# A change to a kernel

A Trainium2 kernel in raw Bass. Each change is traced through the code before it is run; then its result is given, and at the end why.

## The inputs

From the reference program:

~~~python
D_MODEL = 1024
BATCH = 1
SEQ = 256
DEPTH = 1
POOL_WIDTH = D_MODEL // 2
POOL_WINDOWS = (2, 4, 8, 16)
POOL_GROUPS = len(POOL_WINDOWS)
POOL_GROUP_DIM = POOL_WIDTH // POOL_GROUPS
HEAD_DIM = 64
ATTN_WIDTH = D_MODEL - POOL_WIDTH
ATTN_HEADS = ATTN_WIDTH // HEAD_DIM
MIX_WIDTH = POOL_WIDTH + ATTN_WIDTH
MOBA_BLOCK = 256
MOBA_TOPK = 3
Q_CHUNK = 128
ROPE_THETA = 10000.0
MEM_LEN = 256
XATTN_HEADS = 4
XATTN_HEAD_DIM = D_MODEL // XATTN_HEADS
D_FF = 2816
CONV_WIDTH = 3
EPS = 1e-6
GRID_W = 64
CTX_LEN = 256
N_HEADS = 6
QK_NOPE_DIM = 128
QK_ROPE_DIM = 64
V_HEAD_DIM = 128
Q_LORA_RANK = 384
KV_LORA_RANK = 256
MLA_WIDTH = N_HEADS * V_HEAD_DIM
FOURIER_GROUPS = 4
FOURIER_GROUP_DIM = 64
FOURIER_WIDTH = FOURIER_GROUPS * FOURIER_GROUP_DIM
MIX_WIDTH_2 = MLA_WIDTH + FOURIER_WIDTH
IN_PROJ_WIDTH = FOURIER_WIDTH + Q_LORA_RANK + KV_LORA_RANK + QK_ROPE_DIM
ROPE_BASE = 10000.0
Q_BLOCK = 128
N_EXPERTS = 32
TOP_K = 4
D_FF_2 = 1024
SWIGLU_LIMIT = 7.0
RMS_EPS = 1e-6
def setup_inputs(seed=0):
    out = dict(first_inputs(seed))
    for name, value in second_inputs(seed + 1).items():
        if name != "x":
            out[name + "_2"] = value
    return out
def setup_inputs(seed=0):
    import zlib
    import numpy as np
    out = dict(_drawn_inputs(seed))
    spreads = {}
    factors = {'q_norm_g': 2.785,
     'norm_xattn_g': 3.32,
     'xq_norm_g': 3.2,
     'conv_b': 4.195,
     'b_mod_2': 2.775,
     'norm_attn_pre_2': 3.139,
     'norm_attn_post_2': 3.244,
     'norm_ffn_post_2': 5.172,
     'norm_q_lat_2': 7.01,
     'norm_kv_lat_2': 5.187,
     'b_router_2': 3.148,
     'b_gate_2': 8.0,
     'b_up_2': 8.0,
     'b_down_2': 8.0}
    for name, (base, spread) in spreads.items():
        noise = np.random.default_rng([zlib.crc32(name.encode()), seed]).standard_normal(out[name].shape)
        drawn = base * np.exp(spread * noise) if base else spread * noise
        out[name] = __import__('jax').numpy.asarray(drawn.astype(out[name].dtype))
    for name, factor in factors.items():
        out[name] = (out[name] * factor).astype(out[name].dtype)
    return out
~~~

## The kernel

This version passes the check below. Parts that the changes do not touch are left out, as marked.

~~~python
import concourse.bass as bass
import numpy as np
from concourse import mybir
from contextlib import ExitStack
D, T, P = 1024, 256, 128
DC = D // P
RING = 12
TILES = 16
HEADS, HEAD = 8, 64
XHEADS, XHEAD = 4, 256
FF = 2816
FF_CHUNKS = FF // P
# ... lines 13 to 16 left out
PART = 4
# ... lines 18 to 72 left out
NUMBER = {name: n for n, name in enumerate(PRODUCTS)}
# ... lines 74 to 119 left out
def build_program(nc, input_in, mem_in, ctx_in, front_w, gate_w, up_w, down_w, table_in,
# ... lines 121 to 126 left out
    with stack:
# ... lines 128 to 132 left out
        first = sb("residual", [P, PARAM_N + DC * T])
# ... lines 134 to 138 left out
        SQ = sb("squares", [P, DC, T])
# ... lines 140 to 205 left out
        gate_n, up_n = flat(SQ, 0), flat(SQ, 2)
        gate_f, up_f = gate_n, up_n
# ... lines 208 to 249 left out
        bank = [stack.enter_context(nc.psum_tensor(f"bank{i}", [P, 512], F32)) for i in range(8)]
        total = bank[0:4]
        bank_gate, bank_up, bank_down, bank_turn = bank[4:8]
        logits_of = [bank_gate[:, t * P:(t + 1) * P] for t in range(2)]
        shift_at = bank_gate[:, 2 * P:2 * P + 2]
        turned_of = [bank_up[:, t * EXPERTS:(t + 1) * EXPERTS] for t in range(2)]
        rank_of_half = [bank_up[:, (2 + t) * EXPERTS:(3 + t) * EXPERTS] for t in range(2)]
        counts_at = bank_gate[:, 288:288 + EXPERTS]
        shift_row_at = bank_up[:, 5 * EXPERTS:6 * EXPERTS]
# ... lines 259 to 320 left out
        s_xs = sem("tokens_ready")
# ... lines 322 to 324 left out
        s_gate_b = sem("gate_biased")
        s_gate_f = sem("gate_clamped")
        s_up_n = sem("up_read")
        s_up_t = sem("up_turned")
        s_up_b = sem("up_biased")
# ... lines 330 to 334 left out
        s_gtev = sem("weights_turned_ready")
# ... lines 336 to 397 left out
        def _(sp):
# ... lines 399 to 419 left out
            for n in range(1, FRONT):
                if n >= RING:
                    before = n - RING
                    if STREAM[before] is None:
# ... lines 424 to 444 left out
            def pair_at(at, w, e, p):
# ... lines 446 to 457 left out
            def load_opening(places):
                for at in places[::2]:
                    w, place, c = opening[at]
                    pair_at(at, w, expert_at(place), c // 2)
            load_opening(range(RING - 4))
            for i, at in enumerate(STASHED):
# ... lines 464 to 484 left out
            def load_place(place, now, before, held=None):
                for part, (w, e) in enumerate(((gate_w, now), (up_w, now), (down_w, before))):
                    for p in range(2):
# ... lines 488 to 492 left out
                        elif at not in STASHED and at not in LATE:
                            pair_at(at, w, e, p)
                    if held is not None and part == 0:
# ... lines 496 to 498 left out
            def load_places(first, end, beside):
                with sp.Fori(first, end) as at:
                    now, before = ordered(at), ordered(at - 1)
                    for part, (w, e) in enumerate(((gate_w, now), (up_w, now), (down_w, before))):
# ... lines 503 to 531 left out
            with sp.If(n > 0):
                with sp.Fori(0, n) as i:
                    e = sp.value_load(extra_e[0:1, bass.ds(i, 1)], min_val=0, max_val=EXPERTS - 1)
                    for part, w in enumerate((gate_w, up_w, down_w)):
# ... lines 536 to 590 left out
        def _(pe):
# ... lines 592 to 632 left out
            def sum_modulation(r, to):
                pe.wait_ge(s_row_of, 1)
                pe.wait_ge(s_mod, mod_steps((r + 1) * DC))
                for q in range(4):
                    for v, part in enumerate(mod_sum[r]):
# ... lines 638 to 680 left out
            for i, name in enumerate(("qs0", "qs1", "ks0", "ks1")):
# ... lines 682 to 1036 left out
                        mm = pe.transpose(o[:, c * P:(c + 1) * P], XTOK[:, t, at:at + P], ident)
                    end(mm)
            def router_product(t):
                pe.wait_ge(s_rg, 1)
                for c in range(DC):
                    if c % 4 == 0:
                        read(pe, f"yt{2 * t + c // 4}")
                    q = c % 4
                    mm = pe.matmul(logits_of[t][32 * q:32 * (q + 1), :], router_g[:, c, :],
                                   YT[t][:, c * P:(c + 1) * P], start=(c < 4), stop=(c >= 4))
                mm.then_inc(s_lg, 1)
            def turn_logits(t):
                pe.wait_ge(s_lge, t + 1)
                pe.matmul(turned_of[t], logits_e[:, t * P:(t + 1) * P], const("fold"),
                          start=True, stop=True).then_inc(s_lt, 1)
            end(mix_product(0, begin("w2o0"), range(DC)))
            pe.wait_ge(s_in["wr"], 32)
            for c in range(DC):
                q = c % 4
                mm = pe.matmul(shift_at[32 * q:32 * (q + 1), :], router_w[:, c, :], mod[:, 3 * DC + c, :],
                               start=(c < 4), stop=(c >= 4))
            mm.then_inc(s_shift, 1)
            end(mix_product(1, begin("w2o1"), range(DC)))
            pe.wait_ge(s_shift_w, 1)
            pe.matmul(shift_row_at, shift_wide, const("fold"), start=True, stop=True).then_inc(s_shift, 1)
            end(mix_product(2, begin("w2o2"), range(DC)))
            turn_rows(0)
            o = begin("w2o3")
            mix_product(3, o, range(0, 2))
            router_product(0)
            mix_product(3, o, range(2, 3))
            turn_logits(0)
            mix_product(3, o, range(3, 6))
            pe.wait_ge(s_choice, 1)
            pe.matmul(rank_of_half[0], const("before"), picked[:, 0, :], start=True,
                      stop=True).then_inc(s_rk, 1)
            end(mix_product(3, o, range(6, DC)))
            def gather_half(t, half):
                to = (bank_down, bank_turn)[half]
                for c in range(4):
                    at = (4 * half + c) * P
                    mm = pe.matmul(to[:, c * P:(c + 1) * P], XTOK[:, t, at:at + P], PICK[:, t, :],
                                   start=(t == 0 and c == 0), stop=(t == 1), skip_group_check=True)
                return mm
            pe.wait_ge(s_pick0, 1)
            gather_half(0, 0)
            gather_half(0, 1)
            turn_rows(1)
            router_product(1)
            keep_warm(2, slot_bank("gt"))
            turn_logits(1)
            keep_warm(6, slot_bank("gt"))
            pe.wait_ge(s_choice, 2)
            pe.matmul(rank_of_half[1], ones[:, :], picked[:, 0, :], start=True, stop=False)
            pe.matmul(rank_of_half[1], const("before"), picked[:, 1, :], start=False,
                      stop=True).then_inc(s_rk, 1)
            pe.matmul(counts_at, ones[:, :], picked[:, 0, :], start=True, stop=False)
            pe.matmul(counts_at, ones[:, :], picked[:, 1, :], start=False, stop=True).then_inc(s_rk, 1)
            def sum_base():
                pe.wait_ge(s_router, 2)
                o = begin("gt")
                for t in range(2):
                    for q in range(4):
                        mm = pe.matmul(o[32 * q:32 * (q + 1), t * P:(t + 1) * P], gates[:, t, :], ident,
                                       start=True, stop=True)
                end(mm)
                for name in ("w2o3", "yt2", "yt3", "gt"):
                    read(pe, name)
                pe.wait_ge(s_in["moe_tables"], 16)
                for part in range(2):
                    if part:
                        pe.wait_ge(s_base, 4)
                    for t in range(2):
                        for half in range(2):
                            q = 2 * half + part
                            of = slice(32 * q, 32 * (q + 1))
                            mm = pe.matmul(total[2 * t + half][:, part * T:(part + 1) * T],
                                           gates_t[of, t * P:(t + 1) * P], b_down[of, :],
                                           start=(part == 0), stop=True, skip_group_check=True)
                            if part == 0:
# ... lines 1117 to 1123 stand in the diff
                        for t in range(2):
                            at = (4 * half + c) * P
                            mm = pe.matmul(to[:, c * P:(c + 1) * P], XTOK[:, t, at:at + P],
                                           PICK[:, t, :], start=(t == 0), stop=(t == 1))
                    mm.then_inc(s_gath, 1)
            def in_ring(r, moved=None):
                slot = (r + FIRST_SLOT) % RING
                here = 16 * (r // RING + 1)
                if moved is None and r in (RING, RING + 2):
                    pe.wait_ge(refill_here[(r - RING) // 2], 16)
                else:
                    pe.wait_ge(expert_here[slot - slot % 2], here if moved is None else moved + here)
                return ring[:, slot, :]
            def expert_product(to, tokens, chunks, first, turns):
                for c in chunks:
                    at = first + c
                    if turns is None and at in SINGLES:
                        pe.wait_ge(single_here[SINGLES.index(at)], 16)
                        weights = single_slab[SINGLES.index(at)]
                    elif turns is None and at in STASHED:
                        pe.wait_ge(stash_here[at - STASHED.start], 16)
                        weights = stash[at - STASHED.start]
                    elif turns is None and at in LATE:
                        pe.wait_ge(late_here[at - LATE.start], 16)
                        weights = late_slab[at - LATE.start]
                    elif turns is None:
                        weights = in_ring(ring_turn(at))
                    else:
                        weights = in_ring(at, turns * 16)
                    for i in range(2):
                        k = 2 * c + i
                        for half in range(2):
                            mm = pe.matmul(to[half * SLOTS:(half + 1) * SLOTS, :], tokens(k),
                                           weights[:, half * D + i * HALF:half * D + (i + 1) * HALF],
                                           start=(k == 0), stop=(k == DC - 1))
                    mm.then_inc(s_chunk, 1)
            def member(m):
                return lambda k: XS[:, k, m * SLOTS:(m + 1) * SLOTS]
            def activated(b):
                def operand(k):
                    at = (2 * (k % 4) + k // 4) * SLOTS
                    return expert_act[b][:, at:at + SLOTS]
                return operand
            def turn_blocks(of, done):
                for j in range(4):
                    mm = pe.transpose(bank_turn[:, j * P:(j + 1) * P], of[:, j * P:(j + 1) * P], ident)
                mm.then_inc(done, 1)
            def turn_weights():
                for t in range(2):
                    mm = pe.transpose(bank_gate[:, t * P:(t + 1) * P], PICKG[:, t, :], ident)
                mm.then_inc(s_gt, 1)
            def combine(done, extra=False):
                pe.wait_ge(s_down_n, done)
                pe.wait_ge(s_gtev, done)
                for t in range(2):
                    for half in range(2):
                        of = slice(half * SLOTS, (half + 1) * SLOTS)
                        mm = pe.matmul(total[2 * t + half][:, :], GT[of, t * P:(t + 1) * P],
                                       down_n[of, :], start=False, stop=True, skip_group_check=True)
                        if half == 0 and extra:
                            mm.then_inc(s_half_comb, 1)
                    mm.then_inc(s_comb, 1)
            def last_down(half, chunks):
                to = (bank_up, bank_down)[half]
                for c in chunks:
                    slot = (EXPERT_CHUNKS - PART - BESIDE + c + FIRST_SLOT) % RING
                    r = EXPERT_CHUNKS - PART - BESIDE + c
                    if half == 0:
                        pe.wait_ge(expert_here[slot - slot % 2], 16 * (r // RING + 1))
                    else:
                        pe.wait_ge(expert_here[slot - slot % 2 + 1], 16)
                    for i in range(2):
                        at = half * D + i * HALF
                        mm = pe.matmul(to[i * SLOTS:(i + 1) * SLOTS, :], activated(0)(2 * c + i),
                                       ring[:, slot, at:at + HALF], start=(c == 0), stop=(c == PART - 1))
                    if half == 1:
                        mm.then_inc(s_chunk, 1)
                    elif c == PART - 1:
                        mm.then_inc(s_half_down, 1)
            def last_combine(half):
                of = (down_n, gate_n)[half]
                pe.wait_ge((s_down_n, s_half_n)[half], (EXPERTS, 1)[half])
                for t in range(2):
                    pe.matmul(total[2 * t + half][:, :], GT_last[:, t * P:(t + 1) * P], of,
                              start=False, stop=True, skip_group_check=True)\
                        .then_inc((s_half_comb, s_comb)[half], 1)
            def expert(e, m, turns, first, next_pair, here=None, combined=None, later=False, base=False):
                if m == 0:
                    pe.wait_ge(s_xs, here * 2)
                expert_product(bank_gate, member(m), range(4), first, turns)
                if combined is not None:
                    combine(combined)
                if base:
                    sum_base()
                pe.wait_ge(s_up_n, e)
                expert_product(bank_up, member(m), range(2), first + PART, turns)
# ... lines 1220 to 1238 stand in the diff
                else:
                    combine(e)
            pe.wait_ge(s_picked, 1)
            for half in range(2):
                gather_half(1, half).then_inc(s_gath, 1)
            pe.wait_ge(s_counts, 1)
            for c in range(PART):
                pe.wait_ge(s_xs, c + 1)
                expert_product(bank_gate, member(0), range(c, c + 1), 0, None)
            expert_product(bank_up, member(0), range(2), PART, None)
            pe.wait_ge(s_gate_n, 1)
            turn_blocks(gate_n, s_gate_t)
            expert_product(bank_up, member(0), range(2, 4), PART, None)
            pe.wait_ge(s_up_n, 1)
            pe.wait_ge(s_gate_b, 1)
            turn_blocks(up_n, s_up_t)
            def wide_product(banks, tokens, first, turns):
                for c in range(PART):
                    weights = in_ring(ring_turn(first + c))
                    for i in range(2):
                        k = 2 * c + i
                        for half in range(2):
                            mm = pe.matmul(banks[half][:, :], tokens(k),
                                           weights[:, half * D + i * HALF:half * D + (i + 1) * HALF],
                                           start=(k == 0), stop=(k == DC - 1))
                    mm.then_inc(s_chunk, 1)
            def turn_wide(of, banks, done):
                for j in range(DC):
                    mm = pe.transpose(banks[j // 4][:, (j % 4) * P:(j % 4 + 1) * P],
                                      of[:, j * P:(j + 1) * P], ident)
                mm.then_inc(done, 1)
            wide_tokens = lambda k: XS[:, k, :]
            wide_operand = lambda k: wide_act[:, k * P:(k + 1) * P]
            def chunk_of(e):
                return 2 * PART + (e - 1) * ITEM_CHUNKS
            def double_expert(e):
                first, pair_at = chunk_of(e), e // 2
                pe.wait_ge(s_xs, 4 * pair_at + 4)
                pe.wait_ge(s_up_n, e)
                wide_product((bank_gate, bank_up), wide_tokens, first, None)
                pe.wait_ge(s_up_b, e)
                wide_product((bank_down, bank_turn), wide_tokens, first + PART, None)
                pe.wait_ge(s_gate_n, e + 1)
                turn_wide(wide_gate_n, (bank_gate, bank_up), s_gate_t)
                pe.wait_ge(s_up_n, e + 1)
                pe.wait_ge(s_ea, e)
                expert_product(bank_down, activated(1), range(4), first + 2 * PART, None)
                pe.wait_ge(s_weighted, e)
                pe.wait_ge(s_gate_b, e + 1)
# ... lines 1288 to 1294 stand in the diff
                expert_product(bank_gate, member(0), range(4), first, None)
                expert_product(bank_up, member(0), range(2), first + PART, None)
                pe.wait_ge(s_gate_n, e + 1)
                turn_blocks(gate_n, s_gate_t)
                expert_product(bank_up, member(0), range(2, 4), first + PART, None)
                pe.wait_ge(s_weighted, e)
                turn_weights()
                pe.wait_ge(s_up_n, e + 1)
                pe.wait_ge(s_gate_b, e + 1)
                turn_blocks(up_n, s_up_t)
                pe.wait_ge(s_ea, e)
                pe.wait_ge(s_up_b, e + 1)
                wide_product((bank_down, bank_turn), wide_operand, first + 2 * PART, None)
                pe.wait_ge(s_down_n, e)
                pe.wait_ge(s_gtev, e)
                for t in range(2):
                    for half in range(2):
                        mm = pe.matmul(total[2 * t + half][:, :], GT[:, t * P:(t + 1) * P],
                                       wide_down_n[:, half * HALF:(half + 1) * HALF],
                                       start=False, stop=True, skip_group_check=True)
                    mm.then_inc(s_comb, 1)
            for e in (1, 2):
                expert(e, e % 2, None, chunk_of(e), e // 2 + 1 if e % 2 else None, e + 2,
                       e - 1 if e > 1 else None, True, e == 1)
            with pe.Fori(1, AHEAD // 2 - 1) as g:
                expert(g * 2 + 1, 1, g * 2, 2 * PART, g + 1, None, g * 2, True)
                expert(g * 2 + 2, 0, g * 2, 2 * PART + ITEM_CHUNKS, None, g * 2 + 4, g * 2 + 1, True)
            for e in range(AHEAD - 1, AHEAD + 3):
                expert(e, e % 2, None, chunk_of(e), e // 2 + 1 if e % 2 else None, e + 2, e - 1, True)
            with pe.Fori(AHEAD // 2 + 1, DOUBLE // 2 - 1) as g:
                expert(g * 2 + 1, 1, g * 2, 2 * PART - STASH, g + 1, None, g * 2, True)
                expert(g * 2 + 2, 0, g * 2, 2 * PART + ITEM_CHUNKS - STASH, None, g * 2 + 4, g * 2 + 1, True)
            expert(DOUBLE - 1, 1, None, chunk_of(DOUBLE - 1), DOUBLE // 2, None, DOUBLE - 2)
            double_expert(DOUBLE)
            expert_after_double(DOUBLE + 1)
            with pe.Fori(0, (HELD - DOUBLE) // 2 - 1) as g:
                expert(g * 2 + DOUBLE + 2, 1, g * 2 + DOUBLE + 1, 2 * PART - STASH,
                       g + DOUBLE // 2 + 2, None, None, True)
                expert(g * 2 + DOUBLE + 3, 0, g * 2 + DOUBLE + 1, 2 * PART + ITEM_CHUNKS - STASH, None,
                       g * 2 + DOUBLE + 6, g * 2 + DOUBLE + 2)
            expert(HELD, 1, None, chunk_of(HELD), HELD // 2 + 1, None, None, True)
            expert(HELD + 1, 0, None, chunk_of(HELD + 1), None, HELD + 4, HELD)
            with pe.Fori(HELD // 2 + 1, PINNED // 2) as g:
                expert(g * 2, 1, g * 2 - 1, 2 * PART - BESIDE, g + 1, None, None, True)
                expert(g * 2 + 1, 0, g * 2 - 1, 2 * PART + ITEM_CHUNKS - BESIDE, None, g * 2 + 4, g * 2)
            last = EXPERTS - 1
            for e in range(PINNED, last, 2):
                expert(e, 1, None, chunk_of(e), e // 2 + 1, None, None, True)
                if e + 1 < last:
                    expert(e + 1, 0, None, chunk_of(e + 1), None, e + 4, e)
            expert(last, 0, None, chunk_of(last), None, last + 3, last - 1, True)
            pe.wait_ge(s_weighted, EXPERTS)
            turn_weights()
            pe.wait_ge(s_ea, EXPERTS)
            last_down(0, range(2))
            combine(EXPERTS - 1)
            last_down(0, range(2, 4))
            last_down(1, range(4))
            pe.wait_ge(s_gtev, EXPERTS)
            last_combine(0)
            last_combine(1)
            pe.wait_ge(s_router, 3)
            n = pe.value_load(n_extra[0:1, 0:1], min_val=0, max_val=EXTRA_MAX)
            with pe.If(n > 0):
                with pe.Fori(0, n) as i:
                    item = i + EXPERTS
                    pe.wait_ge(s_up_b, item)
                    gather(i + PAIRS, lambda: None)
                    pe.wait_ge(s_xs, i * 4 + 4 * PAIRS + 4)
                    pe.wait_ge(s_gtev, item)
                    expert_product(bank_gate, member(0), range(4), EXPERT_CHUNKS - BESIDE, i)
                    expert_product(bank_up, member(0), range(2), EXPERT_CHUNKS - BESIDE + PART, i)
                    pe.wait_ge(s_gate_n, item + 1)
                    turn_blocks(gate_n, s_gate_t)
                    pe.wait_ge(s_weighted, item + 1)
                    turn_weights()
                    expert_product(bank_up, member(0), range(2, 4), EXPERT_CHUNKS - BESIDE + PART, i)
                    pe.wait_ge(s_up_n, item + 1)
                    pe.wait_ge(s_gate_b, item + 1)
                    turn_blocks(up_n, s_up_t)
                    keep_warm(11, bank_up)
                    pe.wait_ge(s_ea, item + 1)
                    expert_product(bank_down, activated(0), range(4), EXPERT_CHUNKS - BESIDE + 2 * PART, i)
                    keep_warm(3, bank_up)
                    combine(item + 1, True)
            pe.wait_ge(s_gtev, n + EXPERTS)
        @block.scalar
        def _(act):
# ... lines 1383 to 1428 left out
            for i, name in enumerate(("q0", "q1", "k0", "k1")):
# ... lines 1430 to 1437 left out
            for i, name in enumerate(("qs0", "qs1", "ks0", "ks1")):
# ... lines 1439 to 1451 left out
            for i, stage in enumerate(("q0", "q1", "k0", "k1")):
# ... lines 1453 to 1462 left out
            def exps(ranges, unit, at, in_, scale):
                act.wait_ge(s_max, unit + 1)
                for i, (a, b) in enumerate(ranges):
# ... lines 1466 to 1578 left out
            squares(SQ[:, 4:7, :], QL)
            copy_out("xfo", UF[:, :, :], pair(slot_bank("xfo")))
            exchange_halves(KX[:, 7:8, :], KX[:, 2:3, :])
            root("qls", SQ[:, 4, :], slot_bank("qls")[:, 0:T], 1.0 / QLAT)
            for t in range(2):
                copy_out(f"fa{t}", PR[:, t, :], slot_bank(f"fa{t}")[:, :])
            def latent_values(t):
                for half in range(2):
                    copy_out(f"va{t}{half}", V2[:, t, half * 384:(half + 1) * 384],
                             slot_bank(f"va{t}{half}")[:, 0:384])
            def latent_keys(h):
                copy_out(f"kn{h}", KN[:, h, :], slot_bank(f"kn{h}")[:, :])
            def latent_queries(j):
                copy_out(f"qn{j}", QN[:, 2 * j:2 * j + 2, :], pair(slot_bank(f"qn{j}")))
            latent_values(0)
            copy_out("fb", PT[:, 0:2, :], pair(slot_bank("fb")))
            latent_values(1)
            copy_out("fw", MIX[:, 6:8, :], pair(slot_bank("fw")))
            latent_values(2)
            latent_values(3)
            copy_out("qp0", QR[:, 0:2, :], pair(slot_bank("qp0")))
            read(act, "qp0")
            exchange_halves(SQ[:, 5:7, :], QR[:, 0:2, :])
            copy_out("qp1", QR[:, 2, :], slot_bank("qp1")[:, 0:T])
            read(act, "qp1")
            exchange_halves(SQ[:, 7:8, :], QR[:, 2:3, :])
            latent_queries(0)
            for h in range(4):
                latent_keys(h)
            def latent_exps(h, t):
                for i in range(2):
                    exps(((0, 2 * T),), HEADS + XHEADS + latent_unit(h, t, i), 2 * t + i,
                         score_bank[t][i], (NOPE + ROPE) ** -0.5)
            load_table(ACT.Exp)
            latent_exps(0, 0)
            latent_exps(0, 1)
            latent_keys(4)
            latent_keys(5)
            latent_queries(1)
            latent_queries(2)
            for h in range(0, LHEADS, 2):
                for t in range(2):
                    for i in range(2):
                        name = f"at{h + i}{t}"
                        copy_out(name, PT[:, 4 * i:4 * i + 4, t * P:(t + 1) * P],
                                 slot_bank(name).rearrange("p (c n) -> p c n", c=4))
                if h + 2 < LHEADS:
                    latent_exps(h + 2, 0)
                    latent_exps(h + 2, 1)
                for i in range(2):
                    copy_out(f"ao{h + i}", MIX[:, h + i, :], slot_bank(f"ao{h + i}")[:, 0:T])
            load_table(ACT.Sqrt)
            def row_squares(of, at, half):
                return act.activation(junk[half], of, ACT.Square,
                                      accum_out=stats[:, at + half:at + half + 1])
            def mix_squares(t, half):
                name = f"w2o{2 * t + half}"
                full(act, name)
                row_squares(slot_bank(name)[:, :], 70 + 2 * t, half).then_inc(s_mix_sq, 1)
                act.wait_ge(s_mix_sq, 2 * t + half + 1)
            def mean_base(at, base):
                step(act.activation(stats[:, base:base + 1], stats[:, at:at + 1], ACT.Identity,
                                    bias=eps[:, 0:1], scale=1.0 / D))
            def mean_root(at, base, to, done):
                act.activation(stats[:, to:to + 1], stats[:, at:at + 1], ACT.Sqrt,
                               bias=stats[:, base:base + 1], scale=1.0 / D).then_inc(done, 1)
            def row_stats(t):
                for half in range(2):
                    act.wait_ge(s_xnew, 2 * t + half + 1)
                    step(row_squares(XTOK[:, t, half * HALF:(half + 1) * HALF], 76 + 2 * t, half))
                    if half == 0:
                        mean_base(76 + 2 * t, 86 + t)
                mean_root(77 + 2 * t, 86 + t, 82 + t, s_row_root)
            mix_squares(0, 0)
            mean_base(70, 84)
            mix_squares(0, 1)
            mean_root(71, 84, 74, s_mix_root)
            row_stats(0)
            mix_squares(1, 0)
            mean_base(72, 85)
# ... lines 1659 to 1666 stand in the diff
                        ins = act.activation(XS[:, k, :], bank_of[:, c * P:(c + 1) * P], ACT.Identity,
# ... lines 1668 to 1674 stand in the diff
                               scale=1.0, accum_out=stats[:, 66 + t:67 + t]).then_inc(s_gate_v, 1)
                act.wait_ge(s_gate_v, t + 1)
            def gate_and_up(item, gate_done, up_done, b, first=False):
                act.wait_ge(s_chunk, gate_done)
                if not first:
                    act.wait_ge(s_ug, item)
                act.activation(gate_n, bank_gate[:, :], ACT.Copy).then_inc(s_gate_n, 1)
                act.wait_ge(s_gate_f, item + 1)
                act.activation(expert_act[b], gate_f, ACT.Sigmoid, scale=ALPHA).then_inc(s_sig, 1)
                act.wait_ge(s_chunk, up_done)
                if not first:
                    act.wait_ge(s_ea, item)
                act.activation(up_n, bank_up[:, :], ACT.Copy).then_inc(s_up_n, 1)
            def down(done):
                act.wait_ge(s_chunk, done)
                act.activation(down_n, bank_down[:, :], ACT.Copy).then_inc(s_down_n, 1)
            def expert(e, next_pair, b):
                gate_and_up(e, e * ITEM_CHUNKS, e * ITEM_CHUNKS + PART, b)
                if next_pair is not None:
                    tokens(next_pair)
                down(e * ITEM_CHUNKS + 2 * PART)
            def double_expert(e):
                act.wait_ge(s_chunk, e * ITEM_CHUNKS)
                act.activation(wide_gate_n[:, 0:HALF], bank_gate[:, :], ACT.Copy)
                act.activation(wide_gate_n[:, HALF:D], bank_up[:, :], ACT.Copy).then_inc(s_gate_n, 1)
                act.wait_ge(s_chunk, e * ITEM_CHUNKS + PART)
                act.activation(wide_up_n[:, 0:HALF], bank_down[:, :], ACT.Copy)
                act.activation(wide_up_n[:, HALF:D], bank_turn[:, :], ACT.Copy).then_inc(s_up_n, 1)
                act.wait_ge(s_gate_f, e + 1)
                act.activation(wide_sig, wide_gate_f, ACT.Sigmoid, scale=ALPHA).then_inc(s_sig, 1)
                down(e * ITEM_CHUNKS + 2 * PART)
                tokens(e // 2 + 1)
            def expert_after_double(e):
                gate_and_up(e, e * ITEM_CHUNKS, e * ITEM_CHUNKS + PART, 0)
                act.wait_ge(s_chunk, e * ITEM_CHUNKS + 2 * PART)
                act.activation(wide_down_n[:, 0:HALF], bank_down[:, :], ACT.Copy)
                act.activation(wide_down_n[:, HALF:D], bank_turn[:, :], ACT.Copy).then_inc(s_down_n, 1)
            gate_and_up(0, PART, 2 * PART, 0, True)
            with act.Fori(0, DOUBLE // 2 - 1) as g:
                expert(g * 2 + 1, g + 1, 1)
                expert(g * 2 + 2, None, 0)
            expert(DOUBLE - 1, DOUBLE // 2, 1)
            double_expert(DOUBLE)
            expert_after_double(DOUBLE + 1)
            with act.Fori(0, (EXPERTS - DOUBLE) // 2 - 1) as g:
                expert(g * 2 + DOUBLE + 2, g + DOUBLE // 2 + 2, 1)
                expert(g * 2 + DOUBLE + 3, None, 0)
            act.wait_ge(s_half_down, 1)
            act.activation(down_n, bank_up[:, :], ACT.Copy).then_inc(s_down_n, 1)
            load_table(ACT.Sqrt)
            act.wait_ge(s_chunk, EXPERT_CHUNKS)
            act.activation(gate_n, bank_down[:, :], ACT.Copy).then_inc(s_half_n, 1)
            act.wait_ge(s_router, 3)
            n = act.value_load(n_extra[0:1, 0:1], min_val=0, max_val=EXTRA_MAX)
            with act.If(n > 0):
                with act.Fori(0, n) as i:
                    tokens(i + PAIRS)
                    gate_and_up(i + EXPERTS, i * ITEM_CHUNKS + EXPERT_CHUNKS + PART,
                                i * ITEM_CHUNKS + EXPERT_CHUNKS + 2 * PART, 0)
                    down(i * ITEM_CHUNKS + EXPERT_CHUNKS + ITEM_CHUNKS)
                load_table(ACT.Sqrt)
            def out_squares(t, half):
                act.activation(up_n, total[2 * t + half][:, :], ACT.Square,
                               accum_out=stats[:, 70 + 2 * t + half:71 + 2 * t + half]).then_inc(s_out_sq, 1)
                act.wait_ge(s_out_sq, 2 * half + t + 1)
            for t in range(2):
                act.wait_ge(s_half_comb, n * 2 + (1 + t))
                out_squares(t, 0)
            for t in range(2):
                act.wait_ge(s_comb, n * 2 + (2 * EXPERTS - 1 + t))
                out_squares(t, 1)
                act.wait_ge(s_out_base, t + 1)
                mean_root(71 + 2 * t, 84 + t, 74 + t, s_root)
        @block.vector
        def _(dve):
            n_dve, n_h, n_soft, n_rot = [0], [0], [0], [0]
            def step(ins, to=s_dve, n=n_dve):
                ins.then_inc(to, 1)
                n[0] += 1
                dve.wait_ge(to, n[0])
# ... lines 1755 to 1784 left out
            def add_products(names, stage, between=None):
                for j, name in enumerate(names):
# ... lines 1787 to 1801 left out
            def modulate(r, k):
# ... lines 1803 to 1807 left out
                for v, to in enumerate(mod_sum[r]):
# ... lines 1809 to 1869 left out
            for i, name in enumerate(("qs0", "qs1", "ks0", "ks1")):
# ... lines 1871 to 1902 left out
            def normalise(ranges, unit, at):
# ... lines 1904 to 1906 left out
                for i, (a, b) in enumerate(ranges):
# ... lines 1908 to 2149 left out
            def pick_half(t, ranks):
                for m, rank_of in enumerate(ranks):
# ... lines 2152 to 2192 left out
            def gate_side(item, e):
                dve.wait_ge(s_gate_t, item + 1)
                dve.tensor_tensor(as3(gate_f), as3(bank_turn[:, :]), bias(b_gate, e), ADD)\
                    .then_inc(s_gate_b, 1)
                dve.wait_ge(s_gate_b, item + 1)
                dve.tensor_scalar(gate_f, gate_f, LIMIT, None, ALU.min).then_inc(s_gate_f, 1)
            def up_side(item, e, b):
                dve.wait_ge(s_up_t, item + 1)
                dve.tensor_tensor(as3(up_f), as3(bank_turn[:, :]), bias(b_up, e), ADD)\
                    .then_inc(s_up_b, 1)
                dve.wait_ge(s_up_b, item + 1)
# ... lines 2204 to 2211 left out
            def weights_turned(item, GT=GT):
                dve.wait_ge(s_gt, item + 1)
                dve.tensor_copy(GT, bank_gate[:, 0:T]).then_inc(s_gtev, 1)
# ... lines 2215 to 2233 left out
            def double_expert(item, e):
                dve.wait_ge(s_gate_t, item + 1)
                add_bias(wide_gate_f, (bank_gate, bank_up), b_gate, e, s_gate_b)
                dve.wait_ge(s_gate_b, item + 1)
# ... lines 2238 to 2243 left out
                dve.wait_ge(s_up_t, item + 1)
                add_bias(wide_up_f, (bank_turn, bank_up), b_up, e, s_up_b)
                dve.wait_ge(s_up_b, item + 1)
# ... lines 2247 to 2375 left out
    half = HEAD // 2
# ... lines 2377 to 2426 left out
    both = lambda n: up[:, n].reshape(-1, P, P)
# ... lines 2428 to 2503 left out
~~~

## The check

Each version is built for the chip and then run in the instruction-level simulator with its race detector on. The run must end, and the outputs must be finite and agree with the reference within bounds. A version can fail by a data race, a semaphore race, a deadlock, NaN or inf, wrong values, a read of memory that it has not written, or a refusal by the build. The simulator fills memory that was never written with NaN and refuses most reads of bytes that still belong to an earlier tile.

## Change 1, to the kernel above

~~~diff
--- before.py
+++ after.py
@@ -1117,7 +1117,7 @@
                                 mm.then_inc(s_base, 1)
             def gather(g, bank_read):
                 pe.wait_ge(s_picked, g + 1)
-                for half, to in enumerate((bank_down, bank_turn)):
+                for half, to in enumerate((bank_down, bank_gate)):
                     if half == 1:
                         bank_read()
                     for c in range(4):
@@ -1220,19 +1220,21 @@
                 pe.wait_ge(s_gate_n, e + 1)
                 pe.wait_ge(s_up_b, e)
                 turn_blocks(gate_n, s_gate_t)
-                expert_product(bank_up, member(m), range(2, 4), first + PART, turns)
                 pe.wait_ge(s_weighted, e)
                 turn_weights()
+                expert_product(bank_up, member(m), range(2, 4), first + PART, turns)
                 if next_pair is not None:
-                    gather(next_pair, lambda: pe.wait_ge(s_gate_b, e + 1))
+                    gather(next_pair, lambda: pe.wait_ge(s_gtev, e))
+                    pe.wait_ge(s_up_n, e + 1)
+                    pe.wait_ge(s_gate_b, e + 1)
+                    turn_blocks(up_n, s_up_t)
                     pe.wait_ge(s_xs, next_pair * 4 + 2)
                 pe.wait_ge(s_ea, e)
                 expert_product(bank_down, activated(1 - m), range(2), first + 2 * PART, turns)
-                pe.wait_ge(s_up_n, e + 1)
-                pe.wait_ge(s_gate_b, e + 1)
-                if next_pair is not None:
-                    pe.wait_ge(s_xs, next_pair * 4 + 4)
-                turn_blocks(up_n, s_up_t)
+                if next_pair is None:
+                    pe.wait_ge(s_up_n, e + 1)
+                    pe.wait_ge(s_gate_b, e + 1)
+                    turn_blocks(up_n, s_up_t)
                 expert_product(bank_down, activated(1 - m), range(2, 4), first + 2 * PART, turns)
                 if later:
                     pe.wait_ge(s_gtev, e)
@@ -1288,7 +1290,7 @@
                 turn_weights()
                 turn_wide(wide_up_n, (bank_turn, bank_up), s_up_t)
                 combine(e)
-                gather(pair_at + 1, lambda: pe.wait_ge(s_up_b, e + 1))
+                gather(pair_at + 1, lambda: pe.wait_ge(s_gtev, e))
             def expert_after_double(e):
                 first, pair_at = chunk_of(e), (e + 1) // 2
                 pe.wait_ge(s_xs, 4 * pair_at + 4)
@@ -1659,8 +1661,8 @@
             mix_squares(1, 1)
             mean_root(73, 85, 75, s_mix_root)
             row_stats(1)
-            def tokens(g):
-                for half, bank_of in enumerate((bank_down, bank_turn)):
+            def tokens(g, second=bank_gate):
+                for half, bank_of in enumerate((bank_down, second)):
                     act.wait_ge(s_gath, g * 2 + 1 + half)
                     for c in range(4):
                         k = 4 * half + c
@@ -1668,7 +1670,7 @@
                                              bias=mod[:, 3 * DC + k, 0:1], scale=gains[:, 3, k:k + 1])
                         if c % 2:
                             ins.then_inc(s_xs, 1)
-            tokens(0)
+            tokens(0, bank_turn)
             act.wait_ge(s_router, 1)
             for t in range(2):
                 act.activation(top_x[:, t, 0:4], top_v[:, t, 0:4], ACT.Exp, bias=stats[:, 64 + t:65 + t],
~~~

### Trace

1. Hunks in order.
   - `gather`: the second half now targets `bank_gate` instead of `bank_turn`.
   - `expert` (PE): `turn_weights()` (bank_gate, s_gt) moves before the second half of the up product. The gather's bank wait becomes `s_gtev >= e`. For a `next_pair` item, `turn_blocks(up_n)` (bank_turn, s_up_t) moves directly behind the gather. The wait on s_xs `next_pair*4+4` goes away.
   - `double_expert` (PE): the gather's wait `s_up_b >= e+1` becomes `s_gtev >= e`.
   - ACT `tokens`: the second bank becomes a parameter with default `bank_gate`. Pair 0 passes `bank_turn`.

2. Does pair 0 still match? `gather_half` writes `(bank_down, bank_turn)[half]`, and `tokens(0, bank_turn)` reads those banks. Later pairs come from `gather` and are read with the default. Writer and reader agree on the bank for every pair, the extra loop's `tokens(i + PAIRS)` included.

3. Is bank_gate free for the moved `turn_weights` in item e? Its gate product is copied out by ACT, which increments s_gate_n. PE has passed `pe.wait_ge(s_gate_n, e + 1)` before it, so the read is over. The transposes use `PICKG`, guarded by `pe.wait_ge(s_weighted, e)`, which moved along with them.

4. Is bank_gate free for the second gather half? For e = 1, `turn_weights` brings s_gt to 1. DVE `weights_turned(0)` waits `s_gt >= 1`, copies `bank_gate[:, 0:T]` and brings s_gtev to 1. The gather waits `s_gtev >= 1`. For e = 3 the values are 3 and 3. The bank read is ordered by the wait given.

5. Could that wait hang? PE now needs s_gtev = e before it issues `turn_blocks(up_n, s_up_t)`, on which DVE `up_side(e)` waits. That is a cycle only if DVE runs `up_side` before `weights_turned`. The DVE item body stands in lines left out. PE signals s_gt before s_up_t, which fits the harmless order, and no printed line shows the other one.

6. Does the gather's accumulation survive in bank_gate? Each c issues t = 0 with start, then t = 1 at once without it. The Trainium skill's PSUM page says that a first matmul clears the written bits over the whole 2 KiB bank and leaves the data. The next c therefore clears bits only of columns already summed, and the old weight columns are overwritten. Values hold.

7. Who protects the gathered half until ACT has read it? `tokens(g)` increments s_xs four times per pair. After pair 1 it stands at 8. Expert 2 has `here` = 4 and waits `s_xs >= 8` before its gate product writes bank_gate. `double_expert(DOUBLE)` waits `4*pair_at + 4`, the full count of the pair gathered in DOUBLE-1. In between, item e writes no bank_gate. The down product waits `next_pair*4 + 2`, which covers bank_down's half. Dropping the +4 wait before the up turn is sound, because bank_turn no longer holds tokens.

8. Is bank_turn free for the earlier up turn in items with a `next_pair`? It holds the turned gate, which DVE reads before s_gate_b. `pe.wait_ge(s_gate_b, e + 1)` and `pe.wait_ge(s_up_n, e + 1)` moved with the turn. ACT's up copy waits `s_ea >= e`, which comes from the previous item, so that wait makes no cycle. Items without a `next_pair` keep their own waits in the `next_pair is None` branch.

9. Extra loop: `gather(i + PAIRS, lambda: None)` now writes bank_gate with no wait inside. For i = 0, PE passed `pe.wait_ge(s_gtev, EXPERTS)` earlier. For i = 1, the previous `combine(item + 1, True)` waited on s_gtev for the same copy. Both leave the bank read.

10. `double_expert`: what did the removed `s_up_b >= e+1` protect? `turn_wide(wide_up_n, (bank_turn, bank_up), s_up_t)` fills two banks. DVE reads both in `add_bias(wide_up_f, (bank_turn, bank_up), b_up, e, s_up_b)`. The old gather waited for that read before PE went on. The new wait, `s_gtev >= e`, repeats what `combine(e)` has already waited for. It is raised by the read of bank_gate.

11. What does PE write next in those two banks? In `expert_after_double(DOUBLE+1)` the lines are `pe.wait_ge(s_xs, 4 * pair_at + 4)`, the gate product, then `expert_product(bank_up, member(0), range(2), first + PART, None)`. Unlike `expert`, this function waits on no s_up_n or s_up_b before bank_up. Its wait `s_up_b >= e+1` stands later and, for e = DOUBLE+1, counts the following item.

12. Does another path order DVE's bank_up read before that write?
    - s_xs comes from ACT `tokens`, behind `down` and the gate sigmoid (s_gate_f). None of these follows the up bias.
    - The weight waits follow DMA loads, and no printed line ties those to s_up_b.
    - s_gtev = e answers s_gt, which PE raises before `turn_wide` of up. With DVE in the order of step 5 it precedes the read.
    - s_picked for `pair_at + 1` could carry the order if the pick followed the up bias on DVE. That line is left out.

    No printed edge closes it.

13. And bank_turn? `turn_blocks(gate_n)` waits `s_gate_n >= DOUBLE+2`. ACT increments that only after `act.wait_ge(s_ug, item)` with item = DOUBLE+1. The name and count suggest that the previous up-gate product is done, which is past its bias. That bank looks covered, but this wait comes after the first bank_up product and cannot help there.

14. How would it show? The PE's combine, gather and gate product lie between the turn and the write, so the DVE read is probably over in time and the numbers would be right. The skill's PSUM page requires accesses by two engines to one bank and quadrant to be guarded by semaphore. Here TensorE writes bank_up and VectorE reads it with no visible edge between them.

15. Weighing: the ordinary items, pair 0 and the extra loop close. The fault most likely to be met is a data race on bank_up between the double expert's up bias and the following expert's up product. A hidden order of s_picked or s_gtev on DVE could still close it, and a DVE order opposite to step 5 would hang instead. The forecast is a data race, with real room for a pass.

Verdict before the run: it fails with a data race (chance of passing: 40 in 100).

### Result

The version failed with a data race.

~~~text
PsumBankConflict: PSUM bank conflict (core 0): PE WRITE(bank5) and the earlier DVE READ(bank5) both use PSUM bank 5, partitions 0-31, and nothing orders them: the earlier instruction is DVE instruction #755 and engine PE is only synchronized with DVE instructions through #751.
Prior Instruction I-8058 : DVE TensorTensor out=[dt.float32@cross_values_slab_set+1536:[[2048, 128], [1, 512]]] in=[dt.float32@bank5_set:[[512, 128], [1, 512]], dt.float32@tab_set:R[DVE_tmp_8063][[1828, 128], [2, 4], [0, 128]]] op=AluOpType.add  update:S[up_biased]++1
Current Instruction I-4336 :  PE Matmult wait:S[expert_here6]>=336 out=[dt.float32@bank5_set:[[512, 64], [1, 512]]] in=[dt.float32@ring_set+12288:[[24576, 128], [1, 512]], dt.float32@probs_slab_set:[[2048, 128], [1, 64]]] start_tensor_calc=True stop_tensor_calc=False tile_size=(128, 64) tile_position=(0, 0) 
~~~

## Trying a fix

Steps 10 to 12 found it: bank5 is bank_up, DVE #755, updating up_biased, is the double expert's add_bias read, and PE, synchronized only through #751, starts the next item's up product. A wait for that item's s_up_b belongs before the product, leaving the gather early.

~~~diff
--- before.py
+++ after.py
@@ -1296,4 +1296,5 @@
                 pe.wait_ge(s_xs, 4 * pair_at + 4)
                 expert_product(bank_gate, member(0), range(4), first, None)
+                pe.wait_ge(s_up_b, e)
                 expert_product(bank_up, member(0), range(2), first + PART, None)
                 pe.wait_ge(s_gate_n, e + 1)
~~~

For e = DOUBLE+1 the wait asks for s_up_b = DOUBLE+1, the count the removed gather wait asked for, so it orders the bias reads of bank_up and bank_turn before their next writes. PE has already raised s_up_t and s_gath, so a cycle is unlikely. The main risk is a second conflict after the double expert, in the later items or the extra loop, which the first stop hid. Chance of passing: 85 in 100.

The patched version passed the check.

The run confirms that `pe.wait_ge(s_up_b, e)` orders the double expert's bias read before the next up product, and that the extra wait brings no hang; the patched version was not run on a chip. The patch cures the fault and keeps every line of the change. It gives up only the freedom to start that up product before the bias is done; the gather and the gate product stay free. The body of `add_bias` is left out: the message shows that its read of `bank_up` raises s_up_b, while the claim that its read of `bank_turn` comes before that increment rests on the order of the banks in the call.

## Why change 1 failed

The deciding rule, in the message and the Trainium skill's PSUM page, is that two engines on one bank and quadrant must be ordered. Before the change, the double expert's gather waited `s_up_b >= e + 1`, and that wait also protected `bank_up`, which the gather itself never wrote. On a chip, overlap raises `PSUM_COLLISION` and can corrupt the read. Whether the two would overlap in time there was not tested.

The trace in hindsight. The forecast was right. Steps 10 to 12 decided it. The result settles step 12's doubt: no hidden s_picked or s_gtev edge orders the read. Step 5's hang is settled by the patched version, which keeps the moved lines of `expert` and ran to its end. Steps 5 and 12 rested on DVE lines left out. Step 14's guess that the numbers would be right was not tested, since the failing run stopped at the conflict.

To carry over. When a wait is replaced because one bank it guarded has moved, list every bank used by the awaited instruction and by those ordered before it, and find for each the next access on the waiting engine that conflicts with that use, and what now orders it.
